# A change to a kernel

A Trainium2 kernel in Tile. Each change is traced through the code before it is run; then its result is given, and at the end why.

## The inputs

From the reference program:

~~~python
D_MODEL = 1024
BATCH = 1
SEQ = 256
DEPTH = 2
D_FF = 2752
HEAD_DIM = 64
HEAD_SLOTS = 16
NUM_BUCKETS = 32
T5_MAX_EXACT = 16
T5_MAX_DIST = 128
Q_BLOCK = 128
GATHER_Q_BLOCK = 32
RMS_EPS = 1e-6
NEG_INF = -1e30
MLA_HEADS = 8
MLA_NOPE = 64
MLA_ROPE = 32
MLA_V = 64
MLA_Q_LORA = 256
MLA_KV_LORA = 128
ROPE_THETA = 10000.0
NSA_HEADS = 8
NSA_GROUPS = 2
NSA_HPG = NSA_HEADS // NSA_GROUPS
NSA_CMP_LEN = 32
NSA_CMP_STRIDE = 16
NSA_CMP_HID = 256
NSA_SLC_BLOCK = 64
NSA_SLC_TOP = 8
NSA_WINDOW = 512
NSA_FORCED = 1e6
DIL_PAIRS = ((128, 1), (512, 4), (2048, 16))
DIL_HPG = 4
DIL_SLOTS = len(DIL_PAIRS) * DIL_HPG
MOBA_HEADS = 4
MOBA_BLOCK = 256
MOBA_TOP = 3
EV_SPLITS = (MLA_Q_LORA, MLA_KV_LORA, MLA_ROPE, NSA_HEADS * HEAD_DIM) + (NSA_GROUPS * HEAD_DIM,) * 6 + (3 * NSA_HEADS,)
EV_COLS = sum(EV_SPLITS)
EV_OUT = MLA_HEADS * MLA_V + NSA_HEADS * HEAD_DIM
OD_SPLITS = (DIL_SLOTS * HEAD_DIM,) * 3 + (MOBA_HEADS * HEAD_DIM,) * 3
OD_COLS = sum(OD_SPLITS)
def setup_inputs(seed: int = 0) -> dict:
    key = jax.random.key(seed)
    keys = iter(jax.random.split(key, 32))
    def nrm(shape, scale):
        return jax.random.normal(next(keys), shape, jnp.float32) * scale
    return {
        'x': nrm((BATCH, SEQ, D_MODEL), 1.0),
        'c': nrm((BATCH, D_MODEL), 1.0),
        't5_bias': nrm((NUM_BUCKETS, HEAD_SLOTS), 0.5),
        'ada_w': nrm((DEPTH, D_MODEL, 9 * D_MODEL), D_MODEL ** -0.5),
        'ada_b': nrm((DEPTH, 9 * D_MODEL), 0.02),
        'norm_g': 1.0 + nrm((DEPTH, 3, D_MODEL), 0.05),
        'ffn_w_in': nrm((DEPTH, 2, D_MODEL, 2 * D_FF), D_MODEL ** -0.5),
        'ffn_w_out': nrm((DEPTH, 2, D_FF, D_MODEL), D_FF ** -0.5),
        'ev_w_in': nrm((N_EVEN, D_MODEL, EV_COLS), D_MODEL ** -0.5),
        'ev_w_out': nrm((N_EVEN, EV_OUT, D_MODEL), EV_OUT ** -0.5),
        'mla_q_norm_g': 1.0 + nrm((N_EVEN, MLA_Q_LORA), 0.05),
        'mla_kv_norm_g': 1.0 + nrm((N_EVEN, MLA_KV_LORA), 0.05),
        'mla_w_uq': nrm((N_EVEN, MLA_Q_LORA, MLA_HEADS * (MLA_NOPE + MLA_ROPE)), MLA_Q_LORA ** -0.5),
        'mla_w_ukv': nrm((N_EVEN, MLA_KV_LORA, MLA_HEADS * (MLA_NOPE + MLA_V)), MLA_KV_LORA ** -0.5),
        'mla_qk_g': 1.0 + nrm((N_EVEN, 2, MLA_NOPE + MLA_ROPE), 0.05),
        'nsa_cmp_pe': nrm((N_EVEN, 2, NSA_CMP_LEN, HEAD_DIM), 0.1),
        'nsa_cmp_w1': nrm((N_EVEN, 2, NSA_CMP_LEN * HEAD_DIM, NSA_CMP_HID), (NSA_CMP_LEN * HEAD_DIM) ** -0.5),
        'nsa_cmp_w2': nrm((N_EVEN, 2, NSA_CMP_HID, HEAD_DIM), NSA_CMP_HID ** -0.5),
        'nsa_qk_g': 1.0 + nrm((N_EVEN, 2, HEAD_DIM), 0.05),
        'od_w_in': nrm((N_ODD, D_MODEL, OD_COLS), D_MODEL ** -0.5),
        'od_w_out': nrm((N_ODD, OD_OUT, D_MODEL), OD_OUT ** -0.5),
        'dil_qk_g': 1.0 + nrm((N_ODD, 2, HEAD_DIM), 0.05),
        'moba_qk_g': 1.0 + nrm((N_ODD, 2, HEAD_DIM), 0.05),
    }
def setup_inputs(seed=0):
    import zlib
    import numpy as np
    out = dict(_drawn_inputs(seed))
    spreads = {}
    factors = {'mla_q_norm_g': 8.0,
     'mla_kv_norm_g': 4.141,
     'mla_qk_g': 8.0,
     'nsa_cmp_pe': 4.83,
     'nsa_qk_g': 8.0,
     'dil_qk_g': 8.0,
     'moba_qk_g': 8.0}
    for name, (base, spread) in spreads.items():
        noise = np.random.default_rng([zlib.crc32(name.encode()), seed]).standard_normal(out[name].shape)
        drawn = base * np.exp(spread * noise) if base else spread * noise
        out[name] = jnp.asarray(drawn.astype(out[name].dtype))
    for name, factor in factors.items():
        out[name] = (out[name] * factor).astype(out[name].dtype)
    return out
~~~

## The kernel

This version passes the check below. Parts that the changes do not touch are left out, as marked.

~~~python
import math
from contextlib import ExitStack
import numpy as np
import concourse.bass as bass
import concourse.tile as tile
from concourse import mybir
from concourse._compat import with_exitstack
F32 = mybir.dt.float32
I32 = mybir.dt.int32
F32R = mybir.dt.float32r
AF = mybir.ActivationFunctionType
OP = mybir.AluOpType
AX = mybir.AxisListType
S = 256
D = 1024
DFF = 2752
EPS = 1e-6
NEG = -1e30
NS = 8
XN = 3
SLOT = 2048
HLN = 4
CP_ID, CP_MASK, CP_MC, CP_ROPE, CP_ONE, CP_FOLD, CP_SEL, CP_HM, CP_NEG, CP_W = 0, 128, 384, 416, 544, 576, 640, 768, 776, 806
NROW = 49
NCOPY = 32
R_N, R_D, R_M = 37, 41, 45
# ... lines 27 to 36 left out
):
    nc = tc.nc
    V, A, G, T = nc.vector, nc.scalar, nc.gpsimd, nc.tensor
    def AP(src, off, dims):
        return bass.AP(tensor=src.tensor, offset=src.offset + off, ap=[list(d) for d in dims])
    const = ctx.enter_context(tc.tile_pool(name="const", bufs=1))
    slots = ctx.enter_context(tc.tile_pool(name="slots", bufs=NS))
    hl = ctx.enter_context(tc.tile_pool(name="hl", bufs=HLN))
    keep = ctx.enter_context(tc.tile_pool(name="keep", bufs=1))
    small = ctx.enter_context(tc.tile_pool(name="small", bufs=4))
    psum = ctx.enter_context(tc.tile_pool(name="psum", bufs=4, space=bass.MemoryType.PSUM))
    dram = ctx.enter_context(tc.tile_pool(name="dram", bufs=1, space=bass.MemoryType.DRAM))
    ctx.enter_context(tc.manual_schedule())
    def acc():
        return psum.tile([128, 512], F32, tag="acc", name="acc")
    def wps():
        return psum.tile([128, 512], F32, tag="w", name="wps")
    jobs, tiles, done_flags = [], {}, []
# ... lines 55 to 57 left out
    def add_job(name, parts):
        index[name] = len(jobs)
        jobs.append((name, parts))
        done_flags.append(False)
    live = []
    def pump():
        while nxt[0] < len(jobs):
# ... lines 65 to 74 left out
            t = slots.tile([128, SLOT], F32, name="slot")
# ... lines 76 to 80 left out
    def take(name):
        assert name in tiles, name
        front[0] = max(front[0], index[name])
        return tiles[name]
    def done(name):
        done_flags[index[name]] = True
        tiles.pop(name)
        pump()
# ... lines 89 to 93 left out
    def add_piece(name, src, dst, rows, cols, last):
        pieces.append((name, src, dst, rows, cols, last, phase[0]))
    owed = []
    def settle():
        while owed:
            owed.pop(0)()
    def prep(later=False):
        if npre[0] >= len(pieces):
            return False
        name, src, dst, rows, cols, last, ph = pieces[npre[0]]
        if name not in tiles:
            return False
        if extra["live"] < extra["n"] and ph == extra["phase"]:
            pool = extra["pool"]
            extra["live"] += 1
        elif len(ready) - extra["live"] < HLN:
            pool = hl
        else:
            return False
        npre[0] += 1
        w = src(take(name))
        h = pool.tile([128, 1024], F32R, tag="H", name="H")
        l = pool.tile([128, 1024], F32R, tag="L", name="L")
        hv, lv = dst(h[0:rows, 0:cols]), dst(l[0:rows, 0:cols])
        A.activation(hv, w, AF.Copy)
        def rest():
            V.tensor_tensor(lv, w, hv.bitcast(F32), op=OP.subtract)
            if last:
                done(name)
        ready.append((h, l, pool))
        if later:
            owed.append(rest)
        else:
            rest()
        return True
    def piece(i):
        settle()
        while len(ready) <= i:
            if not prep():
                bg_next()
        return ready[i][0:2]
    def pop(n=1):
        for _ in range(n):
            if ready.pop(0)[2] is not hl:
                extra["live"] -= 1
        while prep():
            pass
    def mm3(o, sh, sl, wh, wl, start, stop):
        T.matmul(o, lhsT=sh, rhs=wh, start=start, stop=False)
        T.matmul(o, lhsT=sh, rhs=wl, start=False, stop=False)
        T.matmul(o, lhsT=sl, rhs=wh, start=False, stop=stop)
    def ada_job(i, s):
        for jh in range(2):
            add_job(("ada", i, s, jh), [(
                lambda t: t[:, 0:2048].rearrange("p (j c) -> p j c", j=4),
                AP(ada_w, i * D * 9 * D + jh * 4 * 9 * D + s * 512, [[8 * 9 * D, 128], [9 * D, 4], [1, 512]]))])
    WI = 2 * DFF
    ident_dst = lambda v: v
    def ab_job(f, c, kh):
        i, w = divmod(f, 2)
        base = (i * 2 + w) * D * WI
        width = 512 if c < 5 else 192
        nk = 2 if c < 5 else 4
        parts = []
        for s in range(2):
            parts.append((
                lambda t, s=s: t[:, s * nk * width:(s + 1) * nk * width].rearrange("p (k c) -> p k c", k=nk),
                AP(ffn_w_in, base + kh * nk * 128 * WI + s * DFF + c * 512,
                   [[WI, 128], [128 * WI, nk], [1, width]])))
        add_job(("ab", f, c, kh), parts)
    def o_job(f, u):
        i, w = divmod(f, 2)
        ob = (i * 2 + w) * DFF * D
        if u < 10:
            add_job(("o", f, u), [(
                lambda t: t[:, 0:2048].rearrange("p (k c) -> p k c", k=2),
                AP(ffn_w_out, ob + u * 256 * D, [[D, 128], [128 * D, 2], [1, D]]))])
        else:
            add_job(("o", f, 10), [
                (lambda t: t[:, 0:1024], AP(ffn_w_out, ob + 2560 * D, [[D, 128], [1, D]])),
                (lambda t: t[0:64, 1024:2048], AP(ffn_w_out, ob + 2688 * D, [[D, 64], [1, D]]))])
    def u_piece(f, u, kp):
        c, h = divmod(u, 2)
        n = 256 if u < 10 else 192
        width = 512 if c < 5 else 192
        nk = 2 if c < 5 else 4
        kh, kk = divmod(2 * kp, nk)
        add_piece(("ab", f, c, kh),
                  lambda t: t[:, 0:2 * nk * width].rearrange("p (s k c) -> p k s c", s=2, k=nk)
                  [:, kk:kk + 2, :, 256 * h:256 * h + n],
                  lambda v: v.rearrange("p (k s c) -> p k s c", k=2, s=2), 128, 4 * n,
                  (h == 1 or u == 10) and kk + 2 == nk)
    def o_piece(f, u, ft):
        rows = 64 if (u, ft) == (10, 1) else 128
        add_piece(("o", f, u), lambda t: t[0:rows, 1024 * ft:1024 * ft + 1024], ident_dst, rows, 1024, ft == 1)
    def ffn_stream(f, ada, first=None):
        ada = list(ada)
        n = len(ada)
        share = [0, 0] + [n * c // 4 for c in range(5)] if first else [n * c // 5 for c in range(6)] + [n]
        phase[0] = f
        for c in range(6):
            for kh in range(4 if c < 5 else 2):
                if c == 0 and kh == 2 and first:
                    first()
                ab_job(f, c, kh)
            if c:
                o_job(f, 2 * c - 1)
            o_job(f, 2 * c)
            if f == 0 and c == 2:
                add_job("bias", lambda: write_bias())
            for a in ada[share[c]:share[c + 1]]:
                ada_job(*a)
        for u in range(11):
            if u == 0 and first:
                for uu in range(2):
                    for kp in range(2):
                        u_piece(f, uu, kp)
                for uu in range(2):
                    for kp in range(2, 4):
                        u_piece(f, uu, kp)
            elif not (u == 1 and first):
                for kp in range(4):
                    u_piece(f, u, kp)
# ... lines 217 to 222 left out
    def norm_ada(n):
        i, b = divmod(n, 3)
        return [(i, 6 * b + s) for s in (0, 2, 1, 3)]
    def gate_ada(n):
        i, b = divmod(n, 3)
        return [(i, 6 * b + s) for s in (4, 5)]
# ... lines 229 to 231 left out
    plan_ada = {"f0": gate_ada(0) + norm_ada(1) + norm_ada(2)[0:2], "ev": gate_ada(1) + norm_ada(2)[2:4],
                "f1": gate_ada(2) + norm_ada(3) + norm_ada(4), "f2": gate_ada(3) + norm_ada(5),
                "od": gate_ada(4), "f3": gate_ada(5)}
    ffn_stream(0, plan_ada["f0"], first=lambda: [ada_job(*a) for a in norm_ada(0)[2:4]])
    phase[0] = -1
    EVC = (((0, 0, 416), (416, 928, 384)), ((0, 416, 512), (512, 1312, 408)))
# ... lines 238 to 268 left out
    for q in range(6):
        for kh in range(2):
            add_job(("odi", q, kh), [(
                lambda t: t[:, 0:2048].rearrange("p (k c) -> p k c", k=4),
                AP(od_w_in, kh * 512 * 3072 + (0, 1, 2, 4, 5, 3)[q] * 512, [[3072, 128], [128 * 3072, 4], [1, 512]]))])
            if q in (1, 3) and kh == 0:
                ada_job(*od_ada.pop(0))
            for k in range(2):
# ... lines 277 to 286 left out
    xs = [keep.tile([128, D], F32, name=f"x{t}") for t in range(2)]
    cact = const.tile([128, 8], F32, name="cact")
    craw = const.tile([128, 8], F32, name="craw")
    cp = const.tile([128, CP_W], F32, name="cp")
    es0 = ExitStack()
    fp0 = es0.enter_context(tc.tile_pool(name="ffn0", bufs=2))
    setup_cm = tc.tile_pool(name="setup", bufs=1)
    setup = setup_cm.__enter__()
    rows = [setup.tile([n, 128], F32, name=f"rows{r}") for r, n in enumerate((72, 72, 48, NROW))]
# ... lines 296 to 303 left out
    w2 = const.tile([128, 2, 2, 64], F32, name="w2")
    ropeg = const.tile([128, 2, 32], F32, name="ropeg")
    vec = [const.tile([128, n], F32, name=f"vec{r}") for r, n in enumerate((72, 72, 48, NROW))]
    ones = const.tile([128, 1], F32, name="ones")
    onesr = const.tile([128, 128], F32R, name="onesr")
    V.memset(ones, 1.0)
    bias_c = const.tile([128, 2, 8, 15], F32, name="bias_c")
    scr = dram.tile([24, NCOPY, 384], F32, name="scr")
    t5x = setup.tile([33, 16], F32, name="t5x")
    t5r = setup.tile([128, 16], F32, name="t5r")
    t5d = setup.tile([128, 4, 8], F32, name="t5d")
    rb = setup.tile([16, 4, 384], F32, name="rb")
    oh = setup.tile([33, 1536], F32, name="oh")
    ohw = setup.tile([128, 496], F32, name="ohw")
# ... lines 318 to 338 left out
    def vcol(r):
        return vec[3][:, r:r + 1]
# ... lines 341 to 343 left out
    def write_bias():
        for b0, k, h0, nh in ((0, 0, 8, 8), (8, 1, 0, 4), (12, 2, 4, 4), (16, 3, 8, 4), (20, 0, 12, 4)):
            nc.sync.dma_start(scr[b0:b0 + nh],
                              rb[h0:h0 + nh, k, None, :].to_broadcast([nh, NCOPY, 384]))
    pump()
    A.activation(cact, craw, AF.Silu)
    V.memset(onesr.bitcast(F32), 1.0)
    def rsqrt(r, v, n):
        t = small.tile([128, 32], F32, tag="rs", name="rs")[0:r.shape[0], 0:n]
        V.tensor_scalar(r.bitcast(I32), v.bitcast(I32), -0.5, float(0x5f3759df - 2 ** 22 - 2 ** 31), op0=OP.mult, op1=OP.add)
        for _ in range(3):
            if n == 1:
                V.scalar_tensor_tensor(t, r, v, r, op0=OP.mult, op1=OP.mult)
            else:
                V.tensor_tensor(t, r, r, op=OP.mult)
                V.tensor_tensor(t, t, v, op=OP.mult)
            V.scalar_tensor_tensor(r, t, 1.5, r, op0=OP.subtract, op1=OP.mult)
    def half_mean(v, m):
        V.tensor_scalar(v, v, 0.5 / m, 0.5 * EPS, op0=OP.mult, op1=OP.add)
    modS, modG, gates = {}, {}, {}
    def ada_steps(i, s, factor, eng):
        b, q = divmod(s, 6)
        n = 3 * i + b
        st = []
        first = n == 0 and q < 4
        def part(jh):
            w = take(("ada", i, s, jh))[:, 0:2048].rearrange("p (j c) -> p j c", j=4)
            c4 = cact[:, 4 * jh:4 * jh + 4]
            if jh == 0:
                st.extend(small.tile([128, 512], F32, tag="ada", name="ada", bufs=3) for _ in range(1))
                if q >= 4:
                    G.memset(st[0], 0.0)
                    G.dma_start(st[0][0:1, :], AP(ada_b, i * 9 * D + s * 512, [[512, 1], [1, 512]]))
            if eng is V:
                a = st[0]
                for j in range(3 if first else 4):
                    if jh == 0 and j == 0 and q < 4:
                        V.tensor_scalar(a, w[:, j], c4[:, j:j + 1], None, op0=OP.mult)
                    else:
                        V.scalar_tensor_tensor(a, w[:, j], c4[:, j:j + 1], a, op0=OP.mult, op1=OP.add)
                if first:
                    if jh == 0:
                        st.append(acc())
                    for c in range(4):
                        T.matmul(st[1][:, c:c + 1], lhsT=w[:, 3, 128 * c:128 * c + 128], rhs=c4[:, 3:4],
                                 start=jh == 0 and c == 0, stop=False, skip_group_check=True)
            else:
                G.tensor_tensor(w, w, c4[:, :, None].to_broadcast([128, 4, 512]), op=OP.mult)
                G.tensor_tensor(w[:, 0:2], w[:, 0:2], w[:, 2:4], op=OP.add)
                if jh == 0 and q < 4:
                    G.tensor_tensor(st[0], w[:, 0], w[:, 1], op=OP.add)
                else:
                    G.tensor_tensor(w[:, 0], w[:, 0], w[:, 1], op=OP.add)
                    G.tensor_tensor(st[0], st[0], w[:, 0], op=OP.add)
            done(("ada", i, s, jh))
        def finA():
            if q >= 4:
                st.extend(keep.tile([128, 512], F32R, tag="ytmp", name="ahl", bufs=2) for _ in range(2))
                A.activation(st[1], st[0], AF.Copy)
                owed.append(lambda: V.tensor_tensor(st[2], st[0], st[1].bitcast(F32), op=OP.subtract))
        def finB():
            settle()
            ps = st[1] if first else wps()
            if q >= 4:
                if q == 4:
                    gates[n] = keep.tile([128, D], F32, tag="gate", name="gate", bufs=1)
                for z in range(2):
                    T.matmul(ps, lhsT=onesr, rhs=st[1 + z], start=z == 0, stop=z == 1)
                A.activation(gates[n][:, (q - 4) * 512:(q - 3) * 512], ps, AF.Copy, scale=factor)
                return
            for c in range(4):
                T.matmul(ps[:, c:c + 1], lhsT=st[0][:, 128 * c:128 * c + 128], rhs=ones,
                         start=c == 0 and not first, stop=c == 3, skip_group_check=True)
            bcol = vec[i][:, 4 * s:4 * s + 4]
            c0 = 4 * (q % 2)
            if q < 2:
                if n not in modS:
                    modS[n] = const.tile([128, 8], F32, name=f"modS{n}")
                V.tensor_tensor(modS[n][:, c0:c0 + 4], ps[:, 0:4], bcol, op=OP.add)
            else:
                if n not in modG:
                    modG[n] = const.tile([128, 8], F32, name=f"modG{n}")
                o = modG[n][:, c0:c0 + 4]
                V.scalar_tensor_tensor(o, ps[:, 0:4], 1.0, bcol, op0=OP.add, op1=OP.add)
                V.tensor_tensor(o, o, vec[2][:, 8 * n + c0:8 * n + c0 + 4], op=OP.mult)
        return [lambda: part(0), lambda: part(1)], finA, finB
    bgq, fins, tick = [], [], [0]
    def bg_fill(lst, eng=V):
        for i, s in lst:
            n = 3 * i + s // 6
            parts, fa, fb = ada_steps(i, s, 1.0 if n % 3 == 1 else 0.5, eng)
            def last(p=parts[1], fa=fa, fb=fb):
                p()
                fins.append((tick[0] + 1, fa))
                fins.append((tick[0] + 2, fb))
            bgq.append((index["ada", i, s, 0], parts[0]))
            bgq.append((index["ada", i, s, 1], last))
    def due(force=False):
        while fins and (force or fins[0][0] <= tick[0]):
            fins.pop(0)[1]()
    def bg(n=2):
        tick[0] += 1
        due()
        lim = index[pieces[npre[0]][0]] if npre[0] < len(pieces) else len(jobs)
        while bgq and n > 0 and bgq[0][0] < lim:
            n -= 1
            bgq.pop(0)[1]()
    def bg_next():
        if len(fins) > 1:
            due(True)
        bgq.pop(0)[1]()
    def bg_flush():
        while bgq:
            bg_next()
        due(True)
    def xtile():
        return keep.tile([128, 1152], F32, tag="xn", name="xn", bufs=3)
    def norm_scale(t, v):
        r = small.tile([128, 1], F32, tag="nr", name="nr")
        rsqrt(r, v, 1)
        xn = xtile()[:, 0:D]
        V.tensor_scalar(xn, xs[t], r, None, op0=OP.mult)
        return xn
    def norm_T(n, two, y, bank):
        yH, yL = y
        yts = []
        for z, (t, q, xn) in enumerate(two):
            ps = bank()
            yt = keep.tile([128, 4, 128], F32, tag="ytmp", name="ytmp", bufs=2)
            for k in range(4):
                T.transpose(ps[:, 128 * k:128 * k + 128], xn[:, (4 * q + k) * 128:(4 * q + k + 1) * 128], ident)
            for k in range(4):
                kk = 4 * q + k
                src = ps[:, 128 * k:128 * k + 128]
                g, sh = modG[n][:, kk:kk + 1], modS[n][:, kk:kk + 1]
                if z == 0:
                    V.tensor_scalar(yt[:, k], src, g, sh, op0=OP.mult, op1=OP.add)
                else:
                    A.activation(yt[:, k], src, AF.Identity, bias=sh, scale=g)
            yts.append(yt)
        for yt, (t, q, _) in zip(yts, two):
            qs, tsl = slice(4 * q, 4 * q + 4), slice(128 * t, 128 * t + 128)
            A.activation(yH[:, qs, tsl], yt, AF.Copy)
            V.tensor_tensor(yL[:, qs, tsl], yt, yH[:, qs, tsl].bitcast(F32), op=OP.subtract)
    def new_y():
        return tuple(keep.tile([128, 8, S], F32R, tag=f"y{z}", name=f"y{z}", bufs=1) for z in range(2))
    def ybuf(z, dtype=F32):
        return keep.tile([128, 2048], dtype, tag=f"y{z}", name=f"yb{z}", bufs=1)
    def residual(t, o, gate, last):
        ss = small.tile([128, 2], F32, tag="ss", name="ss")
        v = small.tile([128, 2], F32, tag="nv", name="nv")
        for h in range(2):
            sl = slice(512 * h, 512 * h + 512)
            tmp = keep.tile([128, 512], F32, tag="ytmp", name="rtmp", bufs=2)
# ... lines 498 to 507 left out
    class Block:
        def __init__(self, o, n):
            self.o, self.n, self.last = o, n, n == 5
            self.y = None
            self.xn = [None, None]
        def res(self, t):
            v = residual(t, self.o, gates[self.n], self.last)
            if not self.last:
                self.xn[t] = norm_scale(t, v)
        def tr(self, t):
            if self.last:
                return
            if self.y is None:
                self.y = new_y()
            norm_T(self.n + 1, [(t, q, self.xn[t]) for q in range(2)], self.y, wps)
    cnt = [0]
    def evac(dst, src):
        cnt[0] += 1
        if cnt[0] % 2:
            A.activation(dst, src, AF.Copy)
        else:
            V.tensor_copy(dst, src)
    def scaled_evac(dst, src, scale):
        cnt[0] += 1
        if cnt[0] % 2:
            A.activation(dst, src, AF.Identity, scale=scale)
        else:
            V.tensor_scalar(dst, src, scale, None, op0=OP.mult)
    def split_evac(dst, src):
        A.activation(dst[0], src, AF.Copy)
        V.tensor_tensor(dst[1], src, dst[0].bitcast(F32), op=OP.subtract)
    def ffn(f, blk, ada, begin=None):
# ... lines 540 to 542 left out
        with (es0 if f == 0 else ExitStack()) as es:
            fp = fp0 if f == 0 else es.enter_context(tc.tile_pool(name=f"ffn{f}", bufs=2))
            st = {}
            def more():
                extra.update(pool=es.enter_context(tc.tile_pool(name=f"hl{f}", bufs=XN)), n=XN, phase=f)
            o = None
            def mmU(ab, t, kp, m, h, l):
                yH, yL = blk.y
                for kk in range(2):
                    k = 2 * kp + kk
                    tsl = slice(128 * t, 128 * t + 128)
                    sl = slice(kk * 2 * m, (kk + 1) * 2 * m)
                    mm3(ab[:, 0:2 * m], yH[:, k, tsl], yL[:, k, tsl], h[:, sl], l[:, sl], k == 0, k == 7)
            def silu(u, ab, m):
                g = []
                for t in range(2):
                    s = fp.tile([128, 256], F32, tag="s", name="s", bufs=2)
                    A.activation(s[:, 0:m], ab[t][:, 0:m], AF.Silu)
                    gt = fp.tile([128, 256], F32, tag="g", name="g", bufs=4)
                    V.tensor_tensor(gt[:, 0:m], s[:, 0:m], ab[t][:, m:2 * m], op=OP.mult)
                    g.append(gt)
                st[u] = g
            def TT(u, ts):
                m = 256 if u < 10 else 192
                g = st[u]
                if ts[0] == 0:
                    st[u, "T"] = fp.tile([128, 2, 2, S], F32R, tag="gT", name="gT", bufs=3)
                gT = st[u, "T"]
                ps = wps()
                for ft in range(2):
                    mm = min(128, m - 128 * ft)
# ... lines 574 to 584 left out
            def O(u, t, ft, h, l, qs=(0, 1)):
                mm = 64 if (u, ft) == (10, 1) else 128
                gT = st[u, "T"]
                tsl = slice(128 * t, 128 * t + 128)
                for q in qs:
                    sl = slice(512 * q, 512 * q + 512)
                    mm3(o[t][q], gT[0:mm, 0, ft, tsl], gT[0:mm, 1, ft, tsl], h[0:mm, sl], l[0:mm, sl],
                        u == 0 and ft == 0, u == 10 and ft == 1)
            u0 = 0
            if begin:
# ... lines 595 to 598 left out
                late_setup()
                o = [[acc(), acc()] for _ in range(2)]
                TT(0, (0, 1))
                for ft in range(2):
# ... lines 603 to 609 left out
            for u in range(u0, 11):
                m = 256 if u < 10 else 192
                ab = [wps(), wps()]
                if u == 0:
                    for kp in range(4):
                        mmU(ab[0], 0, kp, m, *piece(kp))
                    blk.tr(1)
                    for kp in range(4):
                        mmU(ab[1], 1, kp, m, *piece(0))
                        pop()
                    o = [[acc(), acc()] for _ in range(2)]
                else:
                    for kp in range(4):
# ... lines 623 to 629 left out
                bg(2)
                if begin and u == 8:
                    setup_cm.__exit__(None, None, None)
                    more()
# ... lines 634 to 658 left out
    def attention(ap, units, fill=lambda i: None):
        n = len(units)
        nbmax = max(len(u["br"]) for u in units)
        st = {}
        def s0(i):
            u = units[i]
            st[i] = []
            for qT, kT, _, _ in u["br"]:
                ps = wps()
                T.matmul(ps[:, 0:128], lhsT=qT[:, 0:128], rhs=kT[:, 0:128], start=True, stop=True)
                T.matmul(ps[:, 128:384], lhsT=qT[:, 128:256], rhs=kT[:, 0:256], start=True, stop=True)
                st[i].append(ps)
        def logits(i):
            u = units[i]
            s = xtile().rearrange("p (b c) -> p b c", b=3)
            nm = small.tile([128, 3, 2], F32, tag="nm", name="nm")
# ... lines 675 to 680 left out
            if u.get("joint", False):
                nj = small.tile([128, 2], F32, tag="nj", name="nj")
# ... lines 683 to 685 left out
        def exps(i):
            s, nm = st[i]
            den = small.tile([128, 3, 2], F32, tag="den", name="den")
            for b in range(len(units[i]["br"])):
                for q, c0, c1 in ((0, 0, 128), (1, 128, 384)):
                    A.activation(s[:, b, c0:c1], s[:, b, c0:c1], AF.Exp, scale=-1.0, bias=nm[:, b, q:q + 1],
                                 accum_out=den[:, b, q:q + 1])
            st[i] = (s, den)
        def scale(i):
# ... lines 695 to 697 left out
            rd = small.tile([128, 3, 2], F32, tag="rd", name="rd")
# ... lines 699 to 710 left out
        def turns(i):
            p, _ = st[i]
            pss = []
            for b in range(len(units[i]["br"])):
                ps = acc()
                for q in range(3):
                    T.transpose(ps[:, 128 * q:128 * q + 128], p[:, b, 128 * q:128 * q + 128], ident)
                pss.append(ps)
            st[i] = pss
        def out_of(i):
            pt = ap.tile([128, nbmax, 384], F32, tag="PT", name="PT", bufs=2)
            for b, ps in enumerate(st[i]):
                if b == 2:
                    V.tensor_copy(pt[:, b, :], ps[:, 0:384])
                else:
                    A.activation(pt[:, b, :], ps[:, 0:384], AF.Copy)
            st[i] = pt
        def s3(i):
            pair = [(units[j], st.pop(j), j % 2) for j in (i - 1, i)]
            o = acc()
            first = True
            if "extra" in units[i]:
                units[i]["extra"](o)
                first = False
            nb = len(units[i]["br"])
            for b in range(nb):
                for z in range(2):
                    for u, pt, hp in pair:
                        v = u["br"][b][3]
                        T.matmul(o[64 * hp:64 * hp + 64, 128 * z:256], lhsT=v[z], rhs=pt[:, b, 256 * z:256 + 128 * z],
                                 start=first and b == 0 and z == 0, stop=b == nb - 1 and z == 1,
                                 skip_group_check=True)
            st["o"] = (units[i]["dst"], o)
        def s4():
            if "o" in st:
                d, o = st.pop("o")
                split_evac(d() if callable(d) else d, o[:, 0:256])
# ... lines 748 to 750 left out
        for i in range(n + 2):
            last = 1 <= i <= n
            if i >= 3 and i % 2 == 1:
                s3(i - 2)
            if last:
# ... lines 756 to 769 left out
    def out_proj(oT, nj, n):
        o = [[acc(), acc()] for _ in range(2)]
        blk = Block(o, n)
        def mm(t, j, h, l, qr=(0, 1)):
            tsl = slice(128 * t, 128 * t + 128)
            sh, sl = oT(j)
            for q in qr:
                qs = slice(512 * q, 512 * q + 512)
                mm3(o[t][q], sh[:, tsl], sl[:, tsl], h[:, qs], l[:, qs], j == 0, j == nj - 1)
# ... lines 779 to 796 left out
    def load_bias(dst, b0):
        for a in range(0, 128, NCOPY):
            G.dma_start(dst[a:a + NCOPY], AP(scr, b0 * NCOPY * 384 + 127 - a,
                                             [[383, NCOPY], [NCOPY * 384, dst.shape[1]], [1, 256]]))
    def even(blk, ada):
        bg_fill(ada, G)
        with tc.tile_pool(name="ev", bufs=1) as ep:
            vn = [ep.tile([128, 2, 128], F32, name=f"vn{t}") for t in range(2)]
            vml = [ep.tile([128, 8, 64], F32, name=f"vml{t}") for t in range(2)]
            qT = ep.tile([128, 4, S], F32, name="qTn")
            kZ = ep.tile([128, 2, 2, S], F32, name="kZ")
            gt = ep.tile([128, 2, 24], F32, name="gt")
            VB = ep.tile([128, 4, 2, 64], F32, name="VB")
            PcT = ep.tile([128, S], F32, name="PcT")
            hs = ep.tile([32, 2, 256], F32, name="hs")
            hT = ep.tile([128, 2, 2, 30], F32, name="hT")
            cc = ep.tile([30, 2, 64], F32, name="cc")
            kcT = ep.tile([128, 2, 16], F32, name="kcT")
            Pc = ep.tile([128, 16, 16], F32, name="Pc")
            G.memset(kcT, 0.0)
            G.memset(Pc, 0.0)
            e1_cm = tc.tile_pool(name="ev1", bufs=1)
            e1 = e1_cm.__enter__()
            rtab = e1.tile([128, 2, 2, 2, 32], F32, name="rtab")
# ... lines 821 to 825 left out
            def rot(dst, src, nh, tab):
                t1 = e1.tile([128, 8, 32], F32, name="rot1", tag="rot1")
                t2 = e1.tile([128, 8, 32], F32, name="rot2", tag="rot2")
                G.tensor_tensor(t1[:, 0:nh], src, tab[:, None, 0, :].to_broadcast([128, nh, 32]), op=OP.mult)
                G.tensor_tensor(t2[:, 0:nh, 0:16], src[:, :, 16:32],
                                tab[:, None, 1, 0:16].to_broadcast([128, nh, 16]), op=OP.mult)
                G.tensor_tensor(t2[:, 0:nh, 16:32], src[:, :, 0:16],
                                tab[:, None, 1, 16:32].to_broadcast([128, nh, 16]), op=OP.mult)
                G.tensor_tensor(dst, t1[:, 0:nh], t2[:, 0:nh], op=OP.add)
            pa = [[acc(), acc()] for _ in range(2)]
            pb = []
            def mm(a, h, t, k, ph, pl):
                yH, yL = blk.y
                tsl = slice(128 * t, 128 * t + 128)
                for z, (d, _, n) in enumerate(EVC[h]):
                    mm3(a[t][z][:, 0:n], yH[:, k, tsl], yL[:, k, tsl], ph[:, d:d + n], pl[:, d:d + n], k == 0, k == 7)
            def proj1(k0, k1):
                for k in range(k0, k1):
                    for t in range(2):
                        mm(pb, 1, t, k, *piece(0))
                    pop()
# ... lines 847 to 852 left out
            for k in range(HLN, 8):
                for t in range(2):
                    mm(pa, 0, t, k, *piece(0))
                pop()
            pb.extend([wps(), wps()] for _ in range(2))
            proj1(0, 2)
            c32 = ((0, 256, 256), (256, 384, 128), (384, 416, 32))
            cqn = [e1.tile([128, 416], F32, name=f"cqn{t}") for t in range(2)]
            kn = [e1.tile([128, 2, 128], F32, name=f"kn{t}") for t in range(2)]
            jk = xtile()
            ss = small.tile([128, 2, 3], F32, tag="mss", name="mss")
            rr = small.tile([128, 2, 3], F32, tag="mrr", name="mrr")
# ... lines 865 to 878 left out
            krt = e1.tile([128, 2, 32], F32, name="krt")
# ... lines 880 to 882 left out
            cT = e1.tile([128, 3, S], F32, name="cT")
            for q in range(3):
                ps = acc()
                for t in range(2):
                    T.transpose(ps[:, 128 * t:128 * t + 128], cqn[t][:, 128 * q:128 * q + 128], ident)
                scaled_evac(cT[:, q, :], ps[:, 0:256], vcol(32 + q))
            T4 = keep.tile([128, 4, S], F32, tag="gate", name="T4", bufs=1)
            for t in range(2):
                ps = acc()
                for a in range(4):
                    T.transpose(ps[:, 128 * a:128 * a + 128], kcd[:, t, a].rearrange("p a c -> p (a c)"), ident)
# ... lines 894 to 899 left out
            AA = xtile()[:, 0:1024].rearrange("p (v i a) -> p v i a", v=2, i=16)
# ... lines 901 to 910 left out
            wuq = take(("uq",))[:, 0:1536].rearrange("p (k c) -> p k c", k=2)
            qps = [[acc(), acc()] for _ in range(2)]
            for t in range(2):
                for z, (c0, c1) in enumerate(((0, 480), (480, 768))):
# ... lines 915 to 919 left out
            ssq = small.tile([128, 2, 16], F32, tag="ssq", name="ssq")
            rq = small.tile([128, 2, 16], F32, tag="rq", name="rq")
# ... lines 922 to 932 left out
            for t in range(2):
                f = e1.tile([128, 8, 96], F32, name="qf", tag="qf", bufs=2)
# ... lines 935 to 944 left out
            proj1(6, 8)
            ph = acc()
            w1 = [[take(("w1", kv, z))[:, 0:2048].rearrange("p (k c) -> p k c", k=8) for z in range(2)]
                  for kv in range(2)]
# ... lines 949 to 957 left out
            ss = small.tile([128, 2, 12], F32, tag="nss", name="nss")
            rr = small.tile([128, 2, 12], F32, tag="nrr", name="nrr")
# ... lines 960 to 972 left out
            qn = e1.tile([128, 2, 4, 2, 64], F32, name="qn")
# ... lines 974 to 983 left out
            def turn(src, dst, sc, t):
                for hh in range(2):
                    ps = acc()
                    for j in range(4):
                        T.transpose(ps[0:96, 128 * j:128 * j + 128], src[:, 4 * hh + j, :], ident)
                    scaled_evac(dst[:, 4 * hh:4 * hh + 4, 128 * t:128 * t + 128],
                                ps[0:96, :].rearrange("p (h c) -> p h c", h=4), vec[3][0:96, sc:sc + 1])
            for t in range(2):
                turn(qf[t], qTm, 35, t)
            wukv = take(("ukv",))[:, 0:1024]
            kps = [[wps(), wps()] for _ in range(2)]
            for t in range(2):
                for z in range(2):
# ... lines 997 to 1010 left out
            for t in range(2):
                tsl = slice(128 * t, 128 * t + 128)
                ps = acc()
                for p in range(4):
                    T.transpose(ps[:, 128 * p:128 * p + 128], qn[:, t, p].rearrange("q g c -> q (g c)"), ident)
                scaled_evac(qT[:, :, tsl], ps.rearrange("p (a c) -> p a c", a=4), gq["n"])
                ps = acc()
                for b in range(2):
                    T.transpose(ps[:, 128 * b:128 * b + 128], kn[t][:, b], ident)
                for g in range(2):
                    scaled_evac(kZ[:, :, g, tsl], ps[:, 0:256].rearrange("p (a c) -> p a c", a=2), gk["n"][g])
            for t in range(2):
                kf = e1.tile([128, 8, 96], F32, name="qf", tag="qf", bufs=2)
# ... lines 1024 to 1027 left out
                turn(kf, kTm, 36, t)
            pz = wps()
            for kv in range(2):
                T.matmul(pz[0:32, 256 * kv:256 * kv + 256],
# ... lines 1032 to 1038 left out
            with tc.tile_pool(name="ev2", bufs=1) as e2:
                oT = e2.tile([128, 4, 2, S], F32R, name="oT")
                ba = e2.tile([128, 8, 256], F32, name="ba")
                kcn = e2.tile([30, 2, 64], F32, name="kcn")
                Sc = e2.tile([128, 16, 15], F32, name="Sc")
                vrep = e2.tile([128, 64], F32, name="vrep")
                cm = e2.tile([128, 16], F32, name="cm")
                cd = e2.tile([128, 16], F32, name="cd")
                sk = e2.tile([30, 1], F32, name="sk")
                rk = e2.tile([30, 1], F32, name="rk")
# ... lines 1049 to 1053 left out
                def c0():
                    ps = hold["p"] = acc()
                    for kv in range(2):
                        for k in range(2):
                            c = 64 * kv + 32 * k
                            T.transpose(ps[:, c:c + 32], hs[:, kv, 128 * k:128 * k + 128], ident[0:32, 0:32])
                def c1():
                    V.tensor_copy(hT, hold["p"][:, 0:128].rearrange("p (v k c) -> p v k c", v=2, k=2)[:, :, :, 0:30])
                    pc = hold["p"] = acc()
                    for kv in range(2):
                        for k in range(2):
                            T.matmul(pc[0:30, 64 * kv:64 * kv + 64], lhsT=hT[:, kv, k, :], rhs=w2[:, kv, k, :],
                                     start=k == 0, stop=k == 1)
                def c2():
                    V.tensor_copy(cc, hold["p"][0:30, 0:128].rearrange("p (v c) -> p v c", v=2))
                    A.activation(kcn[:, 0], cc[:, 0], AF.Square, accum_out=sk)
                    ps = hold["p"] = acc()
                    T.matmul(ps[:, 0:64], lhsT=cp[0:30, CP_SEL:CP_SEL + 128], rhs=cc[:, 1], start=True, stop=True)
                def c3():
                    half_mean(sk, 64)
                    rsqrt(rk, sk, 1)
                    V.tensor_scalar(kcn, cc[:, 0:1, :].to_broadcast([30, 2, 64]), rk, None, op0=OP.mult)
                    A.activation(vrep, hold["p"][:, 0:64], AF.Copy)
                    ps = hold["p"] = acc()
                    T.transpose(ps[:, 0:30], kcn.rearrange("p a c -> p (a c)"), ident[0:30, 0:30])
                def c4():
                    for g in range(2):
                        gs = slice(64 * g, 64 * g + 64)
                        V.tensor_scalar(kcT[gs, g, 0:15], hold["p"][gs, 15 * g:15 * g + 15], gkn[gs], None, op0=OP.mult)
                    ps = hold["p"] = acc()
                    psv = ps[:, 0:256].rearrange("q (t h n) -> q t h n", t=2, h=8)
                    for t in range(2):
                        for p in range(4):
                            T.matmul(psv[:, t, 2 * p:2 * p + 2, :], lhsT=qT[:, p, 128 * t:128 * t + 128], rhs=kcT,
                                     start=True, stop=True)
                def c5():
                    psv = hold["p"][:, 0:256].rearrange("q (a n) -> q a n", n=16)
                    V.tensor_tensor(Sc, psv[:, :, 0:15], bias_c.rearrange("q t h n -> q (t h) n"), op=OP.add)
                    V.tensor_reduce(cm, Sc, axis=AX.X, op=OP.max)
                    V.tensor_tensor(Sc, Sc, cm[:, :, None].to_broadcast([128, 16, 15]), op=OP.subtract)
                    A.activation(Sc, Sc, AF.Exp)
                def c6():
                    V.tensor_tensor(VB.rearrange("p a g c -> p (a g) c"), vrep[:, None, :].to_broadcast([128, 8, 64]),
                                    cp[:, CP_HM:CP_HM + 8, None].to_broadcast([128, 8, 64]), op=OP.mult)
                    S4 = Sc.rearrange("q (t h) n -> q t h n", t=2)
                    V.tensor_tensor(S4, S4, mc01[:, :, None, :].to_broadcast([128, 2, 8, 15]), op=OP.mult)
                    V.tensor_reduce(cd, Sc, axis=AX.X, op=OP.add)
                    V.tensor_scalar(cd, cd, 1e-30, None, op0=OP.max)
                    V.reciprocal(cd, cd)
                def c7():
                    c4d = cd.rearrange("q (t p g) -> q t p g", t=2, g=2)
                    V.tensor_tensor(c4d, c4d, gt.rearrange("q t (g p b) -> q t p g b", g=2, p=4)[:, :, :, :, 0], op=OP.mult)
                    V.tensor_tensor(Pc[:, :, 0:15], Sc, cd[:, :, None].to_broadcast([128, 16, 15]), op=OP.mult)
                    ps = hold["p"] = acc()
                    for t in range(2):
                        T.transpose(ps[:, 128 * t:128 * t + 128],
                                    Pc[:, 8 * t:8 * t + 8, :].rearrange("q h n -> q (h n)"), ident)
                def c8():
                    V.tensor_copy(PcT, hold["p"][:, 0:256])
                chain = [c0, c1, c2, c3, c4, c5, c6, c7, c8]
                late = (9, 10, 12, 13, 14, 15, 16, 17)
                def fill(i):
                    if 1 <= i <= 9:
                        chain[i - 1]()
                    if i in late:
                        fins.pop(0)[1]()
                    if i >= 13:
                        prep(True)
                gv = gt.rearrange("q t (h b) -> q h b t", b=3)
                o2 = []
                def dst2(p):
                    if not o2:
                        o2.append(ybuf(1, F32R).rearrange("p (j z c) -> p j z c", j=4, z=2))
                    return o2[0][:, p, 0, :], o2[0][:, p, 1, :]
                def mk2(p, g):
                    h = 4 * g + p
                    def extra_(o_):
                        T.matmul(o_[:, 0:256], lhsT=VB[:, p].rearrange("p g c -> p (g c)"), rhs=PcT, start=True,
                                 stop=False, skip_group_check=True)
                    return dict(br=[(qT[:, p, :], kZ[:, b, g, :], ba[:, h, :],
                                     [vn[t][:, b, 64 * g:64 * g + 64] for t in range(2)]) for b in range(2)],
                                extra=extra_, gate=gv[:, h, 1:3, :], dst=lambda: dst2(p))
# ... lines 1136 to 1141 left out
    def odd(blk, ada):
        bg_fill(ada, G)
        with tc.tile_pool(name="od", bufs=1) as op_:
            oT = op_.tile([128, 4, 2, S], F32R, name="oTo")
            vt = [op_.tile([128, 16, 64], F32, name=f"vt{t}") for t in range(2)]
            qT = op_.tile([128, 8, S], F32, name="qTo")
            kZ = op_.tile([128, 8, 2, S], F32, name="kZo")
# ... lines 1149 to 1152 left out
            def proj(c):
                a = [acc(), acc()]
                def mm(t, kp, h, l):
                    yH, yL = blk.y
                    tsl = slice(128 * t, 128 * t + 128)
                    for kk in range(2):
                        k = 2 * kp + kk
                        mm3(a[t], yH[:, k, tsl], yL[:, k, tsl], h[:, 512 * kk:512 * kk + 512],
                            l[:, 512 * kk:512 * kk + 512], k == 0, k == 7)
# ... lines 1162 to 1175 left out
                for c0, c1, kind, h0 in plan[c]:
# ... lines 1177 to 1182 left out
                    ss = small.tile([128, 16], F32, tag="oss", name="oss")
                    rr = small.tile([128, 16], F32, tag="orr", name="orr")
# ... lines 1185 to 1194 left out
            def trans(c):
                for qn, m, h0, kind in nat.pop(c, []):
                    for t in range(2):
                        ps = wps()
                        for j in range(m // 2):
                            T.transpose(ps[:, 128 * j:128 * j + 128],
# ... lines 1201 to 1213 left out
            with tc.tile_pool(name="od2", bufs=1) as o2:
# ... lines 1215 to 1218 left out
                def br(h):
                    return (qT[:, h // 2, :], kZ[:, h // 2, h % 2, :], ba[h // 8][:, h % 8, :], [vt[t][:, h, :] for t in range(2)])
# ... lines 1221 to 1226 left out
    def transpose_rows(r):
        n = rows[r].shape[0]
        ps = acc()
        T.transpose(ps[:, 0:n], rows[r], ident[0:n, 0:n])
        A.activation(vec[r], ps[:, 0:n], AF.Copy)
    def late_setup():
# ... lines 1233 to 1237 left out
        for k in range(4):
            ps = acc()
            T.matmul(ps[0:16, 0:384], lhsT=t5x, rhs=oh[:, 384 * k:384 * k + 384], start=True, stop=True)
            A.activation(rb[:, k, :], ps[0:16, 0:384], AF.Copy)
        for i in range(4):
            sl = slice(32 * i, 32 * i + 32)
            A.activation(t5d[sl, i].rearrange("b (p g) -> b p g", g=2),
                         t5r[sl, 8:16].rearrange("b (g p) -> b p g", g=2), AF.Copy)
        ps = acc()
        psv = ps[:, 0:256].rearrange("q (t n h) -> q t n h", t=2, n=16)
        for t in range(2):
# ... lines 1249 to 1253 left out
                        .to_broadcast([128, 2, 15, 8]), op=OP.add)
    def startup(mmU):
        ab = [[wps(), wps()] for _ in range(2)]
        bg_fill(norm_ada(0))
        parts = [p for _, p in bgq]
        bgq.clear()
        ss = small.tile([128, 4], F32, tag="ss0", name="ss0", bufs=1)
        v = small.tile([128, 2], F32, tag="nv", name="nv")
        r = small.tile([128, 2], F32, tag="nr0", name="nr0", bufs=1)
        for t in range(2):
            for h in range(2):
                tmp = keep.tile([128, 512], F32, tag="ytmp", name="rtmp", bufs=2)
                A.activation(tmp, xs[t][:, 512 * h:512 * h + 512], AF.Square, accum_out=ss[:, 2 * h + t:2 * h + t + 1])
        for z in (0, 2):
            transpose_rows(z)
        V.tensor_tensor(v, ss[:, 0:2], ss[:, 2:4], op=OP.add)
        half_mean(v, D)
        rsqrt(r, v, 2)
        xn = [xtile()[:, 0:D] for _ in range(2)]
        for t in range(2):
            A.activation(xn[t], xs[t], AF.Copy, scale=r[:, t:t + 1])
        for p in parts[0:4]:
            p()
        for q in range(2):
            due(True)
            norm_T(0, [(t, q, xn[t]) for t in range(2)], blk0.y, acc)
            if q == 0:
                piece(3)
                for p in parts[4:]:
                    p()
            for uu in range(2):
                for kp in range(2):
                    for t in range(2):
                        mmU(ab[uu][t], t, 2 * q + kp, 256, *piece(0))
                    pop()
        return ab
    blk0 = Block(None, -1)
    blk0.y = new_y()
    blk = ffn(0, blk0, plan_ada["f0"], begin=startup)
    blk = even(blk, plan_ada["ev"])
    blk = ffn(1, blk, plan_ada["f1"])
    blk = ffn(2, blk, plan_ada["f2"])
    blk = odd(blk, plan_ada["od"])
    ffn(3, blk, plan_ada["f3"])
def _bucket(dist):
    n = np.maximum(dist, 0)
    nf = np.maximum(n, 1).astype(np.float32)
    large = 16 + (np.log(nf / np.float32(16)) / np.float32(math.log(8.0)) * np.float32(16)).astype(np.int32)
    return np.where(n < 16, n, np.minimum(large, 31))
def _constants():
# ... lines 1304 to 1314 left out
    cp[:, CP_FOLD:CP_FOLD + 64] = np.kron(np.eye(2), np.tile(np.eye(32), (2, 1)))
# ... lines 1316 to 1332 left out
_INS = ['x', 'c', 't5_bias', 'ada_w', 'ada_b', 'norm_g', 'ffn_w_in', 'ffn_w_out', 'ev_w_in', 'ev_w_out',
        'mla_q_norm_g', 'mla_kv_norm_g', 'mla_w_uq', 'mla_w_ukv', 'mla_qk_g', 'nsa_cmp_pe', 'nsa_cmp_w1',
        'nsa_cmp_w2', 'nsa_qk_g', 'od_w_in', 'od_w_out', 'dil_qk_g', 'moba_qk_g']
_OUTS = [((1, 256, 1024), 'float32')]
def kernel(**inputs):
# ... lines 1338 to 1345 left out
    for name, a in every:
        a = _np.ascontiguousarray(a)
        arrays[f"in_{name}_dram"] = a
        args.append(nc.dram_tensor(f"in_{name}_dram", a.shape, _mybir.dt.from_np(a.dtype), kind="ExternalInput").ap())
    for i, (shape, dtype) in enumerate(_OUTS):
        dt = _mybir.dt.from_np(_np.dtype(dtype))
        args.append(nc.dram_tensor(f"out_{i}_dram", shape, dt, kind="ExternalOutput").ap())
# ... lines 1353 to 1357 left out
~~~

## The check

Each version is built for the chip and then run in the instruction-level simulator with its race detector on. The run must end, and the outputs must be finite and agree with the reference within bounds. A version can fail by a data race, a semaphore race, a deadlock, NaN or inf, wrong values, a read of memory that it has not written, or a refusal by the build. The simulator fills memory that was never written with NaN and refuses most reads of bytes that still belong to an earlier tile. Tile gives a tile its slot at its first write; tiles of one tag take their slots in the order in which the code first writes them, while other ready work may be reordered; a deadlock over slots is found when the kernel is built.

## Change 1, to the kernel above

~~~diff
--- before.py
+++ after.py
@@ -365,7 +365,7 @@
         b, q = divmod(s, 6)
         n = 3 * i + b
         st = []
-        first = n == 0 and q < 4
+        first = n == 0 and q in (0, 2)
         def part(jh):
             w = take(("ada", i, s, jh))[:, 0:2048].rearrange("p (j c) -> p j c", j=4)
             c4 = cact[:, 4 * jh:4 * jh + 4]
@@ -403,7 +403,7 @@
                 owed.append(lambda: V.tensor_tensor(st[2], st[0], st[1].bitcast(F32), op=OP.subtract))
         def finB():
             settle()
-            ps = st[1] if first else wps()
+            ps = st[1] if first else (acc if n == 0 else wps)()
             if q >= 4:
                 if q == 4:
                     gates[n] = keep.tile([128, D], F32, tag="gate", name="gate", bufs=1)
@@ -1274,6 +1274,7 @@
             A.activation(xn[t], xs[t], AF.Copy, scale=r[:, t:t + 1])
         for p in parts[0:4]:
             p()
+        prep()
         for q in range(2):
             due(True)
             norm_T(0, [(t, q, xn[t]) for t in range(2)], blk0.y, acc)
~~~

### Trace

1. The diff, hunk by hunk.
 - `first = n == 0 and q in (0, 2)`: ada steps (0,1) and (0,3) lose the early `st.append(acc())` and the PE matmuls for j = 3. They run four V terms per half instead.
 - `ps = st[1] if first else (acc if n == 0 else wps)()`: finB takes a PSUM tile of tag "acc" (4 bufs) for every non-first step with n == 0, otherwise tag "w".
 - `prep()` after `parts[0:4]`: one weight piece is split into H/L (pool hl, 4 bufs) before the first `due(True)`.

2. Hunk 1, arithmetic. `norm_ada(0)` gives s = 0, 2, 1, 3. `parts[0:4]` covers q = 0 and 2, `parts[4:]` covers q = 1 and 3. For q = 1, jh = 0: j = 0 writes `a` with tensor_scalar and j = 1..3 add; jh = 1 adds four more. That makes eight terms. Before, it was six on V and two on PE, so the sum is the same. `range(3 if first else 4)` and `if first:` switch together, so no term is lost or doubled.

3. Hunk 1, start flags. For q = 1, finB runs `start=c == 0 and not first`, hence start at c = 0. The Trainium skill's PSUM page says such a matmul clears the written bits of the whole bank on the quadrants written; columns 1..3 then find clear bits and overwrite. Columns 0..3 are all written before V reads `ps[:, 0:4]`. This closes.

4. Hunk 1, acc slots in startup. `parts[0:4]` holds two acc tiles until the q = 0 finB readers. norm_T then takes two more, each read at once. At q = 1, `due(True)` takes one acc tile per finB, read by V directly after its matmuls. At most four are live, and each reader is issued without needing a later acc tile. This closes for the startup steps.

5. Hunk 3. With `ready` empty, `len(ready) - extra["live"] < HLN` permits one piece, and prep returns False when the job is not in `tiles`. That piece is u = 0, kp = 0, whose `last` is false because h = 0, so no slot is released early. The later `piece(3)` fills up to four H/L pairs, which equals HLN. `rest()` runs inline, so L is written. This closes.

6. Hunk 2, which other steps have n == 0? `gate_ada(0)` returns (0,4) and (0,5); `divmod(4, 6)` is (0,4), so n = 3*0 + 0 = 0, q = 4 and 5. `first` is false for both, so finB now calls `acc()` where it called `wps()`. `plan_ada["f0"]` starts with `gate_ada(0)`, so both steps belong to ffn 0.

7. Are acc banks free when those steps run? In the begin branch, `o = [[acc(), acc()] for _ in range(2)]` takes four tiles, the whole tag. `O` accumulates into `o[t][q]`, starting at `u == 0 and ft == 0` and stopping at `u == 10 and ft == 1`.
 In `ffn_stream(0)`, n = 8 and share = [0,0,0,2,4,6,8], so the gate jobs are added at c = 2, behind twelve "ab" jobs and o jobs 0 to 4. `bg` only runs a step whose index is below that of the next piece to prep, and `take` needs the job loaded in one of 8 slots. The gate steps thus fall inside the u loop, well after `o` received its first writes.

8. Can the fifth acc tile still get a slot? It needs one of the four `o` tiles released, after its last access. That access is the evacuation through `Block.res`, `residual(t, self.o, gates[self.n], self.last)`, with n = 0. Part of `residual` is left out, but its call takes `gates[0]`, a dictionary entry made only in finB at q == 4. So finB is emitted before any residual read of `o`.
 The gate matmul `T.matmul(ps, lhsT=onesr, ...)` waits for an `o` slot. That slot waits for residual and for the remaining `O` matmuls up to u = 10, which stand behind the gate matmul on PE. Residual also waits for `gates[0]`, written by `A.activation(gates[n]..., ps, ...)` from the waiting tile. The cycle does not depend on timing.

9. Does an omitted line break this? Part of `ffn` is not shown, but the first gate's production must precede the residual that consumes it, and `o` must be filled before that residual. A flush before `o` exists would need the c = 2 jobs loaded while jobs ahead of them remain unconsumed, which the slot ring excludes.

10. Weighing. The startup changes and the extra prep close. The `n == 0` selector also catches the gate steps q = 4 and 5, asking for a fifth "acc" tile while all four belong to ffn 0's output accumulators. The forecast is a slot deadlock, found at build, before any value is computed.

Verdict before the run: it deadlocks (chance of passing: 3 in 100).

### Result

The version deadlocked.

~~~text
DeadlockException: Deadlock detected!
Tile acc_1338 (needed by I-1340, InstMatmult from kernel.py::411) is waiting for a slot of tag 'acc' (without tag= or offset=, a tile's tag is its name) of pool 'psum' (bufs=4); all of that tag's slots are held by acc_557, acc_558, acc_559, acc_560.
Tile slot_1483 (needed by I-1484, InstDMACopy from kernel.py::77) is waiting for a slot of tag 'slot' (without tag= or offset=, a tile's tag is its name) of pool 'slots' (bufs=8); all of that tag's slots are held by slot_1207, slot_1209, slot_1228, slot_1247, slot_1250, slot_1295, slot_1351, slot_1357.
If the tiles on a line above must be live at the same time, raise bufs= for their tag or give some of them another tag.
  line 1354, in kernel: with _tile.TileContext(nc) as tc:
~~~

## Trying a fix

Steps 6 to 8 found it: acc_1338, needed by matmul I-1340 at line 411, is the gate tile of finB; acc_557 to acc_560 are then the four `o` accumulators. The waiting slot_1483 likely stalls behind it. The `n == 0` choice must exclude q 4 and 5.

~~~diff
--- before.py
+++ after.py
@@ -404,5 +404,5 @@
         def finB():
             settle()
-            ps = st[1] if first else (acc if n == 0 else wps)()
+            ps = st[1] if first else (acc if n == 0 and q < 4 else wps)()
             if q >= 4:
                 if q == 4:
~~~

Gate steps return to tag "w", as in the passing kernel, so nothing asks for a fifth "acc" tile while `o` holds four. Steps q 1 and 3 keep "acc", needed because `ab` holds all four "w" tiles in startup; each is read at once. The remaining risk is a value or race fault in the startup steps or the early `prep()`, hidden until now by the build stop; steps 2 to 5 make that unlikely. Chance of passing: 94 in 100.

The patched version passed the check.

The run confirms that with the gate steps back on tag "w" the build ends and the simulated outputs agree; the patched version was not run on a chip. The patch cures the fault: it narrows the selector by `q < 4` and adds no ordering of its own. Steps q = 1 and 3 keep "acc", so no aim of the change is given up. The run tested the change's three hunks together, so none is proven alone, and no other printed place needs mending.

## Why change 1 failed

A tag's slot returns only after its holder's last access. A tile therefore cannot wait for holders whose last access needs the waiting tile's own result. Before the change, these lines were protected by `wps()`: the gate steps drew from tag "w", whose earlier tiles are read without needing `gates[0]`, while "acc" stayed with the four `o` accumulators.

On a chip. The build stops while the instructions are being ordered, so no program exists and nothing reaches a chip.

The trace in hindsight. Step 6 decided it, and steps 7 and 8 closed the cycle. Recounted, they hold: n = 8 and share = [0,0,0,2,4,6,8], so the gate jobs enter at c = 2 behind twelve "ab" jobs and o jobs 0 to 4. Step 8 rested partly on the left-out body of `residual` and on the left-out lines of `ffn` that build its block with n = 0, and step 9 argued around left-out lines of `ffn`. The holders bear earlier numbers than the waiting tile, which supports step 9, and the deadlock agrees with step 8, though the body of `residual` stays unprinted. The patched version keeps the other startup edits, and its pass agrees with steps 2 to 5 for the simulator.

To carry over. When a condition moves a PSUM tile to another tag, list every step that meets the condition, including later ones, and count that tag's long-lived holders at each such step, here the four `o` accumulators against `bufs=4`.
